# A change to a kernel

A Trainium2 kernel in raw Bass. Each change is traced through the code before it is run; then its result is given, and at the end why.

## The inputs

From the reference program:

~~~python
D_MODEL = 1024
BATCH = 1
SEQ = 256
DEPTH = 1
MIX_WIDTH = D_MODEL
HEAD_DIM = 64
SWA_Q_HEADS = 8
SWA_KV_HEADS = 2
SWA_GROUP = SWA_Q_HEADS // SWA_KV_HEADS
WINDOW = 128
BLOCK = 128
DIFF_HEADS = 4
DIFF_VDIM = 2 * HEAD_DIM
Q_BLOCK = 128
SWA_Q_COLS = SWA_Q_HEADS * HEAD_DIM
SWA_KV_COLS = SWA_KV_HEADS * HEAD_DIM
DIFF_QK_COLS = DIFF_HEADS * 2 * HEAD_DIM
DIFF_V_COLS = DIFF_HEADS * DIFF_VDIM
IN_COLS = SWA_Q_COLS + 2 * SWA_KV_COLS + 2 * DIFF_QK_COLS + DIFF_V_COLS
SWA_OUT = SWA_Q_HEADS * HEAD_DIM
DIFF_OUT = DIFF_HEADS * DIFF_VDIM
MEM_LEN = 256
CROSS_HEADS = 4
CROSS_HEAD_DIM = D_MODEL // CROSS_HEADS
D_FF = 4 * D_MODEL
ROPE_THETA = 10000.0
NORM_EPS = 1e-5
DEPTH_2 = 2
D_FF_2 = 2816
N_EVEN = (DEPTH_2 + 1) // 2
N_ODD = DEPTH_2 // 2
N_ADA = 9
EPS = 1e-6
NEG_INF = -1e30
CONV_WIDTH = 512
CONV_GROUPS = 8
CONV_TAPS = 3
MLA_HEADS = 8
MLA_NOPE = 64
MLA_ROPE = 32
MLA_V = 64
Q_LORA = 256
KV_LORA = 128
HY_IN = 3 * CONV_WIDTH + Q_LORA + KV_LORA + MLA_ROPE
def setup_inputs(seed=0):
    out = dict(first_inputs(seed))
    for name, value in second_inputs(seed + 1).items():
        if name != "x":
            out[name + "_2"] = value
    return out
def setup_inputs(seed=0):
    import zlib
    import numpy as np
    out = dict(_drawn_inputs(seed))
    spreads = {}
    factors = {'g_mix': 3.006,
     'sinks': 7.919,
     'lambda_q1': 3.711,
     'lambda_k2': 8.0,
     'g_diff': 4.324,
     'g_cross': 8.0,
     'g_mem': 8.0,
     'g_mlp': 3.185,
     'g_final': 2.747,
     'norm_g_2': 5.022,
     'final_g_2': 8.43,
     'hy_q_norm_2': 60.353,
     'hy_kv_norm_2': 64.0,
     'nsa_cmp_pe_2': 57.976,
     'nsa_gate_b_2': 64.0,
     'nsa_cmp_w1_2': 3.115}
    for name, (base, spread) in spreads.items():
        noise = np.random.default_rng([zlib.crc32(name.encode()), seed]).standard_normal(out[name].shape)
        drawn = base * np.exp(spread * noise) if base else spread * noise
        out[name] = __import__('jax').numpy.asarray(drawn.astype(out[name].dtype))
    for name, factor in factors.items():
        out[name] = (out[name] * factor).astype(out[name].dtype)
    return out
~~~

## The kernel

This version passes the check below. Parts that the changes do not touch are left out, as marked.

~~~python
import itertools
import math
from contextlib import ExitStack
import numpy as np
import concourse.bass as bass
from concourse import mybir
F32 = mybir.dt.float32
F32R = mybir.dt.float32r
I32 = mybir.dt.int32
ALU = mybir.AluOpType
ACT = mybir.ActivationFunctionType
AX = mybir.AxisListType
P = 128
S = 256
NT = S // P
D = 1024
KC = D // P
# ... lines 18 to 20 left out
HB1, HB2 = 512, 256
N1, N2 = F1 // HB1, F2 // HB2
UNIT = 2048
RING = 3
# ... lines 25 to 30 stand in the diff
C1 = 6.28125
C2 = float(np.floor((TWO_PI - C1) * 2.0 ** 21) / 2.0 ** 21)
C3 = TWO_PI - C1 - C2
PI_LOW = 3.1415925
LAM_INIT = 0.8 - 0.6 * math.exp(0.0)
SWA_SCALE = HD ** -0.5
# ... lines 37 to 43 stand in the diff
    def __init__(self):
        self.who = []
    def add(self, who):
        self.who.append(who)
        return len(self.who) - 1
    def emptied(self, engine, n):
        return sum(engine in w for w in self.who[:n + 1])
# ... lines 51 to 56 left out
class Plan:
    def __init__(self, A):
        self.A = A
# ... lines 60 to 69 left out
        self.left = [None] * KC
# ... lines 71 to 85 left out
        self.ada_open = []
        self.ada_t = None
        self.ada_done = {}
        self.ada_closed = 0
# ... lines 90 to 99 left out
        self.slots.append(dict(n=WIDE if self.wide else RING, zc=self.zc_left))
# ... lines 101 to 105 left out
        last, zc = [None] * WIDE, None
# ... lines 107 to 133 left out
    def linear(self, w, K, N, dst, name, chunk0=0, side=None, tables=False, flush=None, lhs="a",
# ... lines 135 to 138 left out
        wv = w.rearrange("(k p) n -> p k n", p=P)
# ... lines 140 to 142 left out
        for c0, w_, to in blocks:
# ... lines 144 to 177 left out
    def out_begin(self, w, gate=None, k0=0):
        wv = w.rearrange("(k p) n -> p k n", p=P)
        last = self.groups[-1]["g"]
        return dict(w=wv, gate=gate, k0=k0, banks=[2 * ((last + 1 + nb) % 2) for nb in range(2)],
                    taken=[last - 1 + nb for nb in range(2)])
# ... lines 183 to 204 left out
        return dict(acc0=acc0, low=low, host=host, banks=[[o["banks"][nb] + tt for nb in range(2)] for tt in range(NT)], gate=o["gate"])
# ... lines 206 to 251 left out
        return dict(kind="edge_post", edge=st, splits=self.tick(b - 2, b + 1))
# ... lines 253 to 260 left out
        st.update(squares=dict(self.n_squares), rstd=[self.n_rstd - 1, self.n_rstd])
# ... lines 262 to 280 left out
    def gate(self, layer, m):
        self.n_gates += 1
        self.ada_needed(layer, m)
        last = max(self.ada_done[layer, 2 * m + i] for i in range(2))
        self.stage("gate", last=last, t=self.T.add("A"), need=self.x_ready, n=self.n_gates, layer=layer, m=m)
# ... lines 286 to 289 left out
    def o_turn(self, c0, ready, n=None):
# ... lines 291 to 294 left out
    def o_turn_tiles(self, c0, ready, n=None):
# ... lines 296 to 299 left out
    def ada_needed(self, layer, part):
        assert self.ada_closed >= layer * ADA_N + 2 * (part + 1)
    def ada_until(self, units):
        self.ada_room = units
    def ada_unit(self):
        out = []
        for m in list(self.ada_open):
            m["age"] += 1
            out += self.ada_step(m)
        latest = self.ada_open[-1] if self.ada_open else None
        if self.ada_todo and self.ada_room >= 6 and (latest is None or latest["age"] >= self.ada_every[self.ada_n % 2]):
            out += self.ada_start()
        self.ada_room -= 1
        return out
    def ada_step(self, m):
# ... lines 315 to 332 stand in the diff
            m = self.ada_open[0]
            m["age"] += 1
            out += self.ada_step(m)
        return out
    def ada_start(self):
        layer, b = self.ada_todo.pop(0)
        m = dict(layer=layer, b=b, n=self.ada_n, age=0, scores=len(self.groups), norms=self.norm_seen)
        self.ada_n += 1
        self.ada_open.append(m)
        return [("ada_in", dict(m, h=0))]
    def mlp(self, kind, w_up, w_down, n, hb, gate, name):
# ... lines 344 to 347 left out
        def up_unit(j, k0, nk):
            rows = up_v[:, k0:k0 + nk, :]
            if kind == "relu2":
                return self.unit(lambda _: rows[:, :, j * hb:(j + 1) * hb], nk, hb)
            both = rows.rearrange("p a (s f) -> p a s f", s=2)
# ... lines 353 to 356 left out
        def up(i, fills, tts, **kw):
# ... lines 358 to 360 left out
            return ("up", dict(dict(k0=k0, nk=ups[i], u=us[i], fills=fills, tts=tts, cs=range(ups[i]),
# ... lines 362 to 367 left out
        def hid_turn(tt, fills, base):
            t = self.T.add("AD")
            return t, ("hidT", dict(tt=tt, t=t, fill=fills[tt], base=base))
# ... lines 371 to 417 left out
        return dict(acc0=acc0, low=low, host=host, banks=[[2 * tt + nb for nb in range(2)] for tt in range(NT)],
                    gate=gate and (self.n_gates, gate[2]))
    def mlp_tail(self, j, down_unit, downs, t_last, fills, last_base, base, hid_turn):
# ... lines 421 to 424 left out
        if len(downs) == 1:
            before, now = [down_unit(k, 0, downs[0]) for k in (j, j + 1)]
# ... lines 427 to 461 left out
def make_plan(A):
# ... lines 463 to 516 left out
    for layer in range(2):
# ... lines 518 to 557 left out
        else:
# ... lines 559 to 562 left out
            def rows():
                p.turned("w_nsa", 1, ["A"])
                turned.extend(p.keys_turned)
                p.stage("cmp_rows", after=p.last_fill, keys=turned[0])
# ... lines 567 to 633 left out
def attention_turns(p, spec, nest):
    inner = {}
    for i in range(len(spec) + 3):
        if 1 <= i <= len(spec):
            g = spec[i - 1]
            n = (len(g["turn"]) + 3) // 4
            g["rounds"] = [p.T.add("A") for k in range(n)]
# ... lines 641 to 643 left out
        if 2 <= i < len(spec) + 2:
            spec[i - 2]["fill"] = p.U.add("D")
# ... lines 646 to 648 left out
def build(nc, A, out):
    p = make_plan(A)
    ctx = ExitStack()
    with ctx:
        def sb(name, shape, dt=F32):
            return ctx.enter_context(nc.sbuf_tensor(name, [P] + shape, dt))
        def sem(name):
            return ctx.enter_context(nc.semaphore(name))
# ... lines 657 to 662 left out
        aT = sb("aT", [KC, S], F32R)
        aTl = sb("aTl", [KC, S], F32R)
# ... lines 665 to 669 left out
        sp = sb("sp", [2, 1024])
        pT = sb("pT", [2, 8, P])
        tmp = sb("tmp", [2, 512])
# ... lines 673 to 681 stand in the diff
        causal_r = sb("causal_r", [P], F32R)
        band_r = sb("band_r", [S], F32R)
        cmask = sb("cmask", [NT, NC])
        cneg = sb("cneg", [NT, NC])
        prm = sb("prm", [N_PRM])
# ... lines 687 to 693 stand in the diff
        sink = sb("sink", [8])
        nsink = sb("nsink", [8])
        gdiff = sb("gdiff", [1])
# ... lines 697 to 732 left out
        def tbank(n):
            return ps[:, 6 + n % 2, :]
        def sbank(g):
            return ps[:, 2 * (g % 2):2 * (g % 2) + 2, :].rearrange("p a b -> p (a b)")
        w_raw = [sem(f"w_raw{i}") for i in range(RING)]
# ... lines 738 to 743 stand in the diff
        mem_loaded, small_loaded = sem("mem_loaded"), sem("small_loaded")
        prm_loaded, gain_loaded = sem("prm_loaded"), sem("gain_loaded")
        consts_set = sem("consts_set")
        cact_ready, trig_ready, ang_ready = sem("cact_ready"), sem("trig_ready"), sem("ang_ready")
        lam_sums, lam_exps = sem("lam_sums"), sem("lam_exps")
        ss_act, ss_dve, rstd_ready = sem("ss_act"), sem("ss_dve"), sem("rstd_ready")
        root_ready, back_ready = sem("root_ready"), sem("back_root_ready")
        xn_act, xn_dve, xt_ready = sem("xn_act"), sem("xn_dve"), sem("turned_scaled")
        xg_ready, out_act, out_dve = sem("xg_ready"), sem("out_act"), sem("out_dve")
        nhi_ready, nlo_ready = sem("norm_hi_ready"), sem("norm_lo_ready")
        x_ready = sem("x_ready")
        z_roped, v_done, g_done = sem("z_roped"), sem("vector_steps"), sem("pool_steps")
        s_ready, s_taken, m_ready = sem("scores_ready"), sem("scores_taken"), sem("max_ready")
        p_ready, p_mixed, o_stored = sem("probs_ready"), sem("probs_mixed"), sem("o_stored")
        r_ready = sem("act_part_ready")
        dn_ss, dn_r, dn_done = sem("diff_ss"), sem("diff_rstd"), sem("diff_normed")
        gate_kept, gbc_loaded = sem("gate_kept"), sem("gbc_loaded")
        conv_y, conv_hi = sem("conv_y"), sem("conv_hi")
        conv_done, packed, kz_zero = sem("conv_done"), sem("packed"), sem("kz_zero")
        cmp_gathered, masks_set, gdiff_ready = sem("cmp_gathered"), sem("masks_set"), sem("gdiff_ready")
        cmp_r, cmp_rhi, cmp_rlo = sem("cmp_rows"), sem("cmp_rows_hi"), sem("cmp_rows_lo")
        gl_ready, gates_ready, stored = sem("gate_logits"), sem("gates_ready"), sem("stored")
# ... lines 766 to 770 left out
        def wait_emptied(eng, turns, n, j=0):
            n_ = n(j if isinstance(j, int) else 2)
            for who, s in (("A", t_act if turns is T else u_act), ("D", t_dve if turns is T else u_dve)):
# ... lines 774 to 781 left out
        def half(t, tt, h):
# ... lines 783 to 792 left out
        def edge_args(st, c):
# ... lines 794 to 797 left out
            layer, part_ = st["shift"]
# ... lines 799 to 900 left out
        def wait_hi(act, u):
            act.wait_ge(w_raw[u % RING], arrived[u])
            if p.slots[u]["last"] is not None:
# ... lines 904 to 920 left out
                if i:
                    ins.then_inc(w_hi, 1)
        def split_lo(dve, units):
# ... lines 924 to 932 stand in the diff
            for tt in range(NT):
                sy.dma_start(x[:, tt], A["x"][0, tt * P:(tt + 1) * P, :]).then_inc(x_loaded[tt], 16)
            for u, (src, a, b, _) in enumerate(p.units):
# ... lines 936 to 948 left out
            for tt in range(NT):
                for h in range(2):
# ... lines 951 to 954 left out
                    sy.dma_start(out[0, tt * P:(tt + 1) * P, 512 * h:512 * h + 512], half(xn, tt, h)).then_inc(stored, 16)
            sy.wait_ge(stored, 16 * 2 * NT)
        @block.tensor
        def _(pe):
# ... lines 959 to 962 left out
            def turn(t, items, rows=P):
                wait_free(pe, T, lambda j: t)
                for k, (src, col, kp) in enumerate(items):
                    m = src.shape[-1]
                    last = pe.transpose(tbank(t)[0:m, col:col + kp], src, ident[0:kp, 0:kp])
# ... lines 968 to 973 left out
            def params(st):
                pe.wait_ge(consts_set, 2)
                warm(20)
                pe.wait_ge(prm_loaded, 16 * N_PRM_DMA)
                pe.wait_ge(consts_set, N_CONST)
# ... lines 979 to 1027 left out
            def linear(st):
# ... lines 1029 to 1031 left out
                for b, (n0, w, parts, fills, to, post) in enumerate(st["blocks"]):
# ... lines 1033 to 1035 left out
                    for i, tt in order:
# ... lines 1037 to 1039 left out
                        wv, wl = [t.rearrange("p (a b) -> p a b", a=per)[:, :, cols] for t in (hi_of(u), lo_of(u))]
# ... lines 1041 to 1045 left out
                        if to == "conv":
                            for c in range(2):
                                cols = slice((2 * tt + c) * P, (2 * tt + c + 1) * P)
                                for k in range(per):
                                    kc = c0 + k0 + k
                                    hi, lo = lhs[kc]
                                    last = three(bank[:, c * S:(c + 1) * S], wv[:, k, cols], wl[:, k, cols],
                                                 hi[:, kc, :], lo[:, kc, :], i == 0 and k == 0 and c == 0,
                                                 end and k == per - 1 and c == 1)
                        else:
                            for k in range(per):
# ... lines 1057 to 1062 left out
                                last = three(bank[:, 0:w], hi[:, kc, tt * P:(tt + 1) * P],
                                             lo[:, kc, tt * P:(tt + 1) * P], wv[:, k], wl[:, k],
# ... lines 1065 to 1071 left out
                        for what, m in part["ev"]:
                            if what == "ada_out":
                                ada_out(m)
                            elif what == "stage":
                                handle(m)
            def handle(st):
                if st["kind"] in table:
# ... lines 1079 to 1089 stand in the diff
                hb = st["hb"]
                def body(j):
                    for what, e, get in events(st, j):
# ... lines 1093 to 1100 left out
                        elif what == "up":
                            use(lambda j: e["u"])
                            wv, wl = [t.rearrange("p (a b) -> p a b", b=512) for t in (hi_of(e["u"]), lo_of(e["u"]))]
                            for tt in e["tts"]:
                                if e["k0"] == 0:
                                    wait_free(pe, U, lambda j: e["fills"][tt])
                                for c in e["cs"]:
                                    kc = e["k0"] + c
                                    end = kc == KC - 1
                                    if j == 0:
                                        wait_left(st, kc, tt)
                                    last = three(ubank(e["fills"][tt]), aT[:, kc, tt * P:(tt + 1) * P],
                                                 aTl[:, kc, tt * P:(tt + 1) * P], wv[:, c], wl[:, c],
                                                 kc == 0, kc == KC - 1)
# ... lines 1115 to 1118 left out
                        elif what == "down":
                            use(lambda j: e["u"])
                            wait_emptied(pe, T, lambda j: e["t"])
                            wv, wl = [t.rearrange("p (a b) -> p a b", b=D) for t in (hi_of(e["u"]), lo_of(e["u"]))]
# ... lines 1123 to 1269 left out
            def out_part(u, bank, tt, k0, left, start, stop, edge=None):
                use(lambda j: u)
                wv, wl = [t.rearrange("p (a b) -> p a b", b=512) for t in (hi_of(u), lo_of(u))]
# ... lines 1273 to 1286 left out
            def out_rest(st):
# ... lines 1288 to 1291 left out
                for ev in st["ev"]:
                    for what, m in ev:
                        if what == "ada_out":
                            ada_out(m)
            def cmp_hid(st):
                for kv, (u, t) in enumerate(zip(st["units"], st["rounds"])):
# ... lines 1298 to 1300 left out
                    wv, wl = [t.rearrange("p (a b) -> p a b", a=16) for t in (hi_of(u), lo_of(u))]
                    for c in range(16):
                        last = three(tbank(t)[0:32, 0:P], R[kv][:, c, :], Rl[kv][:, c, :], wv[:, c], wl[:, c],
# ... lines 1304 to 1309 left out
            def cmp_out(st):
                for kv, t in enumerate(st["rounds"]):
                    wait_emptied(pe, T, lambda j: st["turned"][kv])
                    wait_free(pe, T, lambda j: t)
                    if kv == 0:
                        last = pe.matmul(tbank(t)[:, 0:2 * NC], w2s[:, 0, :], hidc[:, 0, 0:2 * NC], start=True, stop=True)
                    else:
                        for g in range(2):
                            last = pe.matmul(tbank(t)[0:NC, g * HD:(g + 1) * HD], hidc[:, 1, g * NC:(g + 1) * NC],
                                             w2s[:, 1, 0:HD], start=True, stop=True)
                    last.then_inc(t_ready, 1)
            def gate(st):
                pe.wait_ge(t_dve, T.emptied("D", st["last"]))
                turn(st["t"], [(mod[:, st["layer"], 8 * st["m"]:8 * st["m"] + 8], 0, P)])
            table = dict(params=params, edge=edge, edge_post=edge_post, gate=gate, norm_turn=norm_turn, linear=linear, mlp=mlp, qk1=turns_of, qk_cross=turns_of,
# ... lines 1325 to 1329 left out
        def _(act):
            def rows(dst, r0, n, src):
                act.dma_start(dst[r0:r0 + n], src).then_inc(prm_loaded, 16)
            pr = prm_rows
# ... lines 1334 to 1340 stand in the diff
            rows(pr, G_DIFF, 1, A["g_diff"])
            act.dma_start(pe_rows[0:32, :], A["nsa_cmp_pe_2"][0].rearrange("v (c q) d -> (v c) (q d)", q=2)).then_inc(prm_loaded, 16)
            for l in range(2):
                act.dma_start(ab_rows[0:72, l, :], A["ada_b_2"][l].rearrange("(a b) -> a b", b=P)).then_inc(prm_loaded, 16)
            def edge_squares(st, key, tt, hs=(0, 1)):
                e = st[key]
                for h in hs:
                    src = half(x, tt, h)
# ... lines 1349 to 1359 left out
            def edge_scale(st, tt):
                n = st["x"]["n"]
                act.wait_ge(root_ready, st["root"][tt])
                src = gained(tt, 1) if st["rescale"] else half(x, tt, 1)
                act.activation(half(xn, tt, 1), src, ACT.Copy, scale=rstd[:, n, tt:tt + 1]).then_inc(xn_act, 1)
            def edge_chunk(st, to, c, src):
                scale, shift = edge_args(st, c)
                if shift is None:
# ... lines 1368 to 1373 left out
            def edge_columns(st, tt):
                t0, t1 = st["turns"][tt]
                def chunk(c):
                    return edge_chunk(st, tmp[:, 1, c * P:(c + 1) * P], 4 + c, tbank(t1)[:, c * P:(c + 1) * P])
# ... lines 1378 to 1395 left out
            def edge(st):
                late, b = st.get("late", []), st.get("b")
                if st["last"]:
                    for tt in range(NT):
                        edge_squares(st, "x", tt)
                    for tt, h in ((0, 0), (0, 1), (1, 1)):
                        act.wait_ge(root_ready, st["root"][tt])
                        act.wait_ge(xg_ready, 2 * tt + h + 1)
                        act.activation(half(xn, tt, h), half(z, tt, h), ACT.Copy,
# ... lines 1405 to 1408 left out
                edge_scale(st, 0)
                if st["acc"] is None:
                    edge_squares(st, "x", 1)
# ... lines 1412 to 1418 stand in the diff
                edge_all_squares(st, 1)
                split_hi_half(act, [u for u in late if u > b], 0)
            def edge_post(st):
# ... lines 1422 to 1453 left out
            def ada_load(m):
                if m["scores"]:
                    act.wait_ge(s_ready, m["scores"])
                    act.wait_ge(nlo_ready, m["norms"])
# ... lines 1458 to 1467 stand in the diff
                        handle(post)
                    for part in parts:
                        if not (post and part["end"]):
# ... lines 1471 to 1495 left out
            def mlp(st):
                nk = st["hb"] // P
                def body(j):
                    for what, e, get in events(st, j):
                        if what in ("up", "down"):
                            split_hi(act, e["splits"])
                        if what == "hidT":
                            act.wait_ge(t_ready, e["t"] + 1)
                            act.activation(hT[:, e["base"]:e["base"] + nk, e["tt"] * P:(e["tt"] + 1) * P],
                                           tbank(e["t"])[:, 0:nk * P].rearrange("p (a b) -> p a b", b=P),
                                           ACT.Copy).then_inc(t_act, 1)
                        elif what == "hidP":
                            act.wait_ge(t_ready, e["t"] + 1)
                            act.activation(hT[:, 2 * e["pair"]:2 * e["pair"] + 2, :].rearrange("p a b -> p (a b)"),
                                           tbank(e["t"]), ACT.Copy).then_inc(t_act, 1)
                        elif what == "up" and e["k0"] + e["cs"][-1] == KC - 1:
                            for tt in e["tts"]:
# ... lines 1513 to 1518 left out
                                else:
                                    act.activation(part(tt)[:, 0:HB2], bank[:, 0:HB2], ACT.Silu).then_inc(r_ready, 1)
# ... lines 1521 to 1557 left out
            def probs_out(g):
                for r, t in enumerate(g["rounds"]):
                    m = len(g["turn"][4 * r:4 * r + 4])
                    act.wait_ge(t_ready, t + 1)
                    act.activation(pT[:, g["g"] % 2, 4 * r:4 * r + m, :].rearrange("p a b -> p (a b)"),
                                   tbank(t)[:, 0:m * P], ACT.Copy).then_inc(t_act, 1)
# ... lines 1564 to 1596 left out
            def cmp_hid(st):
                for kv, t in enumerate(st["rounds"]):
                    split_hi(act, st["splits"][kv])
                    act.wait_ge(t_ready, t + 1)
                    act.activation(hid_rows[0:32, kv, :], tbank(t)[0:32, 0:P], ACT.Silu).then_inc(t_act, 1)
            def gate(st):
# ... lines 1603 to 1605 left out
                act.activation(grow[0:8, :], tbank(st["t"])[0:8, 0:P], ACT.Copy).then_inc(t_act, 1)
# ... lines 1607 to 1614 left out
        def _(dve):
# ... lines 1616 to 1623 left out
            def params(st):
                r0, r1 = st["rounds"]
                dve.wait_ge(t_ready, r0 + 1)
                dve.tensor_copy(prm[:, :], tbank(r0)[:, 0:N_PRM]).then_inc(t_dve, 1)
                dve.wait_ge(t_ready, r1 + 1)
                dve.tensor_copy(prm2[:, :], tbank(r1)[:, 0:176]).then_inc(t_dve, 1)
# ... lines 1630 to 1637 left out
            def edge_sum(st, tt, nb):
                acc, xs = st["acc"], half(x, tt, nb)
                if acc["gate"]:
                    dve.wait_ge(v_done, gated[tt, nb])
                    dve.tensor_tensor(xs, half(xn, tt, nb), xs, ALU.add).then_inc(x_ready, 1)
                    return
                dve.wait_ge(acc_done, acc["acc0"] + 2 * tt + nb + 1)
                dve.tensor_tensor(xs, ACC[:, acc["banks"][tt][nb], :], xs, ALU.add).then_inc(x_ready, 1)
                if st["rescale"] and tt == 0:
                    edge_gain_first(st, tt, nb)
            def edge_gain_first(st, tt, nb):
                dve.wait_ge(gain_loaded, 16)
                dve.wait_ge(x_ready, st["added"][tt][nb])
                dve.tensor_tensor(gained(tt, nb), half(x, tt, nb), gbc[:, 512 * nb:512 * nb + 512], ALU.mult).then_inc(x_ready, 1)
# ... lines 1652 to 1654 left out
            def edge_rescale(st, tt):
                n = st["g"]["n"]
                dve.wait_ge(back_ready, tt + 1)
                for h in range(2):
                    dve.tensor_scalar(half(x, tt, h), gained(tt, h), rstd[:, n, tt:tt + 1], None, ALU.mult).then_inc(x_ready, 1)
            def edge_scale(st, tt):
# ... lines 1661 to 1663 left out
                dve.tensor_scalar(half(xn, tt, 0), src, rstd[:, n, tt:tt + 1], None, ALU.mult).then_inc(xn_dve, 1)
# ... lines 1665 to 1669 left out
            def edge_q0(st, tt):
# ... lines 1671 to 1680 left out
                ins.then_inc(t_dve, 1)
                for k in range(2):
                    edge_low(st, k, 2 * k, 2, tt)
            def edge_last(st):
# ... lines 1685 to 1691 left out
                dve.tensor_scalar(half(xn, 1, 0), half(z, 1, 0), rstd[:, st["x"]["n"], 1:2], None, ALU.mult).then_inc(out_dve, 1)
            def edge_gain(st, tt, h):
                dve.wait_ge(gain_loaded, 32)
                dve.wait_ge(x_ready, st["added"][tt][h])
                dve.tensor_tensor(half(z, tt, h), half(x, tt, h), gain[:, 512 * h:512 * h + 512], ALU.mult).then_inc(xg_ready, 1)
            def edge(st):
# ... lines 1698 to 1700 left out
                if st["mod"]:
                    layer, k = st["mod"]
                    dve.wait_ge(t_dve, T.emptied("D", st["mod_last"]))
# ... lines 1704 to 1740 left out
            def split_lo_part(u, i):
# ... lines 1742 to 1744 left out
                ins = dve.tensor_tensor(lo_of(u)[:, c], raw_of(u)[:, c], hi_of(u)[:, c].bitcast(F32), ALU.subtract)
# ... lines 1746 to 1759 left out
            def tables():
                dve.wait_ge(small_loaded, 16 * N_SMALL)
                for i in range(2):
                    link(dve.tensor_tensor(lam2[:, i, :], lamb[:, 2 * i, :], lamb[:, 2 * i + 1, :], ALU.mult))
                    dve.tensor_reduce(lam[:, 2 + i:3 + i], lam2[:, i, :], AX.X, ALU.add).then_inc(lam_sums, 1)
# ... lines 1765 to 1768 left out
                dve.tensor_scalar(gdiff[:, :], prm[:, G_DIFF:G_DIFF + 1], 1.0 - LAM_INIT, None, ALU.mult).then_inc(gdiff_ready, 1)
# ... lines 1770 to 1780 left out
            def norm_split(st):
# ... lines 1782 to 1794 left out
                for r, t in enumerate(st["rounds"]):
# ... lines 1796 to 1799 left out
                    for c in range(m):
                        k = 2 * r + c
                        k += st["col0"]
                        ins = dve.tensor_scalar(tmp[:, (st["lo0"] + r) % 2, c * S:(c + 1) * S],
                                                tbank(t)[:, c * S:(c + 1) * S], prm[:, i + k:i + k + 1], None, ALU.mult)
                        if c < m - 1:
                            continue
                        ins.then_inc(t_dve, 1)
# ... lines 1808 to 1811 left out
            def rope(x1, x2, cos, sin, shape, last):
# ... lines 1813 to 1817 left out
                return [lambda: step(dve.tensor_tensor(t1, x1, cos, ALU.mult)),
# ... lines 1819 to 1822 left out
                        lambda: last(dve.tensor_tensor(x2, t1, t3, ALU.add))]
# ... lines 1824 to 1834 left out
                n_roped[0] += 1
                ins.then_inc(z_roped, 1)
                dve.wait_ge(z_roped, n_roped[0])
            def ada_terms(m):
# ... lines 1839 to 1862 stand in the diff
                    dve.wait_ge(trig_ready, 1)
                    wait_emptied(dve, U, lambda j: st["side"])
                    jobs = rope_first()
                for n0, w, parts, fills, to, post in st["blocks"]:
                    if post:
                        handle(post)
                    for part in parts:
# ... lines 1870 to 1873 left out
                        for what, m in part["ev"]:
                            if what == "ada_q":
                                ada_terms(m)
                        for what, m in part["ev"]:
                            if what == "ada_out":
                                ada_out(m)
# ... lines 1880 to 1885 left out
            def mlp(st):
                nk = st["hb"] // P
                def body(j):
                    for what, e, get in events(st, j):
                        if what in ("up", "down") and not e.get("later"):
                            split_lo(dve, e["splits"])
                        if what == "hidT":
                            to, k0 = slice(e["tt"] * P, (e["tt"] + 1) * P), e["base"]
                            dve.wait_ge(t_act, T.emptied("A", e["t"]))
                            dve.tensor_tensor(hTl[:, k0:k0 + nk, to], tbank(e["t"])[:, 0:nk * P].rearrange("p (a b) -> p a b", b=P),
                                              hT[:, k0:k0 + nk, to].bitcast(F32), ALU.subtract).then_inc(t_dve, 1)
                        elif what == "hidP":
                            hi, lo = [t[:, 2 * e["pair"]:2 * e["pair"] + 2, :].rearrange("p a b -> p (a b)") for t in (hT, hTl)]
                            dve.wait_ge(t_act, T.emptied("A", e["t"]))
                            dve.tensor_tensor(lo, tbank(e["t"]), hi.bitcast(F32), ALU.subtract).then_inc(t_dve, 1)
                        elif what == "up" and e["k0"] + e["cs"][-1] == KC - 1:
                            for tt in e["tts"]:
                                dve.wait_ge(r_ready, st["r0"] + NT * j + tt + 1)
                                bank = ubank(e["fills"][tt])
                                if st["mlp"] == "relu2":
                                    ins = dve.scalar_tensor_tensor(hid(tt), bank, 0.0, part(tt), ALU.max, ALU.mult)
                                else:
                                    ins = dve.tensor_tensor(hid(tt)[:, 0:HB2], bank[:, HB2:2 * HB2],
# ... lines 1909 to 1917 left out
            def turns_of(st):
                for t, dst in zip(st["rounds"], transposes(st)[1]):
                    if "D" in T.who[t]:
# ... lines 1921 to 1923 left out
                        ins.then_inc(t_dve, 1)
            def o_T(st):
                for r, t in enumerate(st["rounds"]):
# ... lines 1927 to 1929 left out
                    if st["ready"] == "diff":
                        dve.wait_ge(gdiff_ready, 1)
                        ins = dve.scalar_tensor_tensor(aTl[to], bank, gdiff[:, 0:1], aT[to].bitcast(F32), ALU.mult, ALU.subtract)
                    else:
                        ins = dve.tensor_tensor(aTl[to], bank, aT[to].bitcast(F32), ALU.subtract)
                    ins.then_inc(t_dve, 1)
            def smax(g, prev):
# ... lines 1937 to 1939 left out
                if prev is not None and not g["psum"]:
                    dve.wait_ge(t_ready, prev["rounds"][-1] + 1)
# ... lines 1942 to 1953 left out
                else:
                    dve.tensor_tensor(s_, ps_, mask.unsqueeze(1).broadcast_to([P, nh, s_.shape[2]]),
                                      ALU.add).then_inc(s_taken, 1)
# ... lines 1957 to 1964 left out
                if kind == "swa":
# ... lines 1966 to 1968 left out
                    ins = dve.tensor_tensor(dsk[:, b, 0, :], sink[:, h0:h0 + 4], negm[:, b, 0:4], ALU.add)
                ins.then_inc(m_ready, 1)
            def after(g):
# ... lines 1972 to 1985 left out
                if kind == "diff":
# ... lines 1987 to 1989 left out
                    for i in range(2):
# ... lines 1991 to 1993 left out
                        ins = dve.scalar_tensor_tensor(p0, p0, rinv[:, b, 2 * i:2 * i + 1], p1, ALU.mult, ALU.add)
# ... lines 1995 to 2004 left out
            def o_out(g):
# ... lines 2006 to 2022 left out
                if to is not o:
                    dve.wait_ge(u_dve, U.emptied("D", f))
                    dve.tensor_tensor(o, o, to, ALU.add).then_inc(o_stored, 1)
# ... lines 2026 to 2046 left out
            def diff_sums(st):
# ... lines 2048 to 2051 left out
                dve.tensor_reduce(dss[:, 0, 4 * tt:4 * tt + 4], tmp[:, tt, :].rearrange("p (h d) -> p h d", d=P),
                                  AX.X, ALU.add).then_inc(dn_ss, 1)
# ... lines 2054 to 2096 left out
            def cmp_rows(st):
                wait_emptied(dve, U, lambda j: st["after"])
                dve.tensor_tensor(gates[:, :, :], z[:, :, 1792:1840], gateb[:, :].unsqueeze(1).broadcast_to([P, NT, 48]),
                                  ALU.add).then_inc(gl_ready, 1)
                wait_emptied(dve, T, lambda j: st["keys"])
                for kv in range(2):
# ... lines 2103 to 2109 left out
                    dve.tensor_tensor(blocks, blocks, prm2[:, 144 + 16 * kv:160 + 16 * kv].unsqueeze(2).broadcast_to(
                        [P, 16, 2 * NC]), ALU.add).then_inc(cmp_r, 1)
# ... lines 2112 to 2119 left out
            def cmp_turn(st):
                for kv, t in enumerate(st["rounds"]):
                    dve.wait_ge(t_ready, t + 1)
                    dve.tensor_copy(hidc[:, kv, :], tbank(t)[:, 0:32]).then_inc(t_dve, 1)
            def cmp_out(st):
                for kv, t in enumerate(st["rounds"]):
                    bank = tbank(t)
# ... lines 2127 to 2138 left out
                    ins.then_inc(t_dve, 1)
# ... lines 2140 to 2142 left out
            table = dict(edge=edge, edge_post=edge_post, norm_stats=norm_stats, norm_rows=norm_rows, norm_split=norm_split,
# ... lines 2144 to 2151 left out
        def _(pool):
# ... lines 2153 to 2155 left out
            def const(ins, wait=False):
                n_set[0] += 1
                ins.then_inc(consts_set, 1)
                if wait:
                    pool.wait_ge(consts_set, n_set[0])
# ... lines 2161 to 2167 stand in the diff
            const(pool.memset(cmask[:, :, :], 1.0), True)
            const(pool.affine_select(out=causal[:, P:S], in_=causal[:, P:S], compare_op=ALU.is_ge, fill=NEG, base=0,
                                     pattern=[[-1, P]], channel_multiplier=1))
            const(pool.affine_select(out=band[:, P:S], in_=band[:, P:S], compare_op=ALU.is_ge, fill=NEG, base=0,
                                     pattern=[[-1, P]], channel_multiplier=1))
            const(pool.affine_select(out=band[:, 0:P], in_=band[:, 0:P], compare_op=ALU.is_gt, fill=NEG, base=0,
                                     pattern=[[1, P]], channel_multiplier=-1))
            for tt in range(NT):
                const(pool.affine_select(out=cmask[:, tt, :], in_=cmask[:, tt, :], compare_op=ALU.is_ge, fill=0.0,
                                         base=tt * P - 31, pattern=[[-16, NC]], channel_multiplier=1), tt == 1)
            const(pool.tensor_scalar(cneg[:, :, :], cmask[:, :, :], -1.0, -NEG, ALU.add, ALU.mult))
            const(pool.memset(kz[:, :, :], 0.0))
            const(pool.memset(kcz[:, :, :], 0.0), True)
            assert n_set[0] == N_CONST
# ... lines 2182 to 2186 left out
            def root(st, tt):
                e = st["x"]
                m = ms[:, 0, tt:tt + 1]
                if st["rescale"]:
                    g, v = st["g"], ms[:, 1, tt:tt + 1]
                    pool.wait_ge(ss_act, g["squares"][tt][1])
                    g_step(pool.tensor_scalar(v, ss[:, g["n"], tt, 0:1], ss[:, g["n"], tt, 1:2], g["eps"], ALU.add, ALU.add))
                    g_step(pool.tensor_scalar(m, v, e["eps"], ss[:, e["n"], tt, 0:1], ALU.mult, ALU.add))
                pool.wait_ge(ss_act, e["squares"][tt][1])
                other = m if st["rescale"] else ss[:, e["n"], tt, 0:1]
                g_step(pool.tensor_scalar(ms[:, 0, tt:tt + 1], ss[:, e["n"], tt, 1:2], other, 0.0 if st["rescale"] else e["eps"],
                                          ALU.add, ALU.add))
# ... lines 2199 to 2209 left out
            small(sink[:, :], A["sinks"][0].partition_broadcast(P))
            small(gateb[:, :], A["nsa_gate_b_2"][0].partition_broadcast(P))
            for i in range(2):
# ... lines 2213 to 2218 stand in the diff
                    pool.wait_ge(squares, st["squares"][who])
                    g_step(pool.tensor_scalar(ms[:, n % 2, tt:tt + 1], ss[:, n, tt, 0:1], 1.0 / st["width"],
                                              st["eps"], ALU.mult, ALU.add))
# ... lines 2222 to 2227 left out
            def turns_less(c):
                g_step(pool.tensor_scalar(flat(kc_), flat(kk), -c, None, ALU.mult))
                g_step(pool.tensor_tensor(flat(ang), flat(kc_), flat(ang), ALU.add))
            def tables():
                pool.wait_ge(small_loaded, 16 * N_SMALL)
# ... lines 2233 to 2238 left out
                for k in range(2):
                    n = g_count(pool.tensor_scalar(flat(kk[:, k]), flat(ang[:, k]), 1 / TWO_PI, 0.25 if k == 0 else 0.0, ALU.mult, ALU.add))
                pool.wait_ge(g_done, n)
                g_step(pool.tensor_scalar(flat(kk), flat(kk), MAGIC, None, ALU.add))
                g_step(pool.tensor_scalar(flat(kk), flat(kk), -MAGIC, None, ALU.add))
                for c in (C1, C2):
                    turns_less(c)
                g_step(pool.tensor_scalar(flat(ang[:, 0]), flat(ang[:, 0]), math.pi / 2, None, ALU.add))
# ... lines 2247 to 2308 left out
    A = {name: nc.dram_tensor("in_" + name, a.shape, mybir.dt.from_np(a.dtype), kind="ExternalInput").ap()
         for name, a in arrays.items()}
# ... lines 2311 to 2314 left out
~~~

## The check

Each version is built for the chip and then run in the instruction-level simulator with its race detector on. The run must end, and the outputs must be finite and agree with the reference within bounds. A version can fail by a data race, a semaphore race, a deadlock, NaN or inf, wrong values, a read of memory that it has not written, or a refusal by the build. The simulator fills memory that was never written with NaN and refuses most reads of bytes that still belong to an earlier tile. The race detector takes semaphore waits and drains, with what follows from them, as order. Queue order serves between TensorE's matmuls and transposes, except in the row-tile case below; on another engine it does not order a compute instruction's write after an earlier compute instruction's read, whatever the distance. It also counts as data races, when nothing orders them, two engines on one PSUM bank and 32-partition quadrant, reads included; two matmuls from different row tiles of one tiling mode into one bank and quadrant; and two Pool instructions in which different Q7 cores both read or both write the same 16 partitions, the cores being counted from each operand's start partition. A wait on an engine's compute instruction covers its earlier compute instructions. Most reads of SBUF or PSUM bytes last written under another tensor's name are refused, padding included.

## Change 1, to the kernel above

~~~diff
--- before.py
+++ after.py
@@ -25,6 +25,7 @@
 WIDE = RING + 1
 ADA_W = 512
 ADA_N = 9 * D // ADA_W
+AK = 2 * KC
 NEG = -1e30
 MAGIC = 1.5 * 2.0 ** 23
 TWO_PI = 2.0 * math.pi
@@ -37,7 +38,7 @@
 CROSS_SCALE = 256 ** -0.5
 MLA_SCALE = 96 ** -0.5
 NC = (S - 32) // 16 + 1
-G_MIX, G_CROSS, G_MEM, G_MLP, NORM_G, C_COL, Q_NORM, KV_NORM, CONV_W = 0, 8, 16, 24, 32, 80, 88, 90, 91
+G_MIX, G_CROSS, G_MEM, G_MLP, NORM_G, C_COL, Q_NORM, KV_NORM, CONV_W = 0, 8, 16, 24, 32, 80, 96, 98, 99
 G_DIFF = CONV_W + 12
 N_PRM = G_DIFF + 1
 class Turns:
@@ -315,18 +316,17 @@
         if m["age"] == 1:
             return [("ada_in", dict(m, h=1))]
         if 2 <= m["age"] <= 5:
-            return [("ada_q", dict(m, q0=2 * (m["age"] - 2), prev=self.ada_t))]
-        if 7 <= m["age"] <= 8:
-            return self.ada_out(m, m["age"] - 7)
+            return [("ada_q", dict(m, q0=4 * (m["age"] - 2), prev=self.ada_t))]
+        if m["age"] == 7:
+            return self.ada_out(m)
         return []
-    def ada_out(self, m, half):
+    def ada_out(self, m):
         t = self.T.add("D")
         self.ada_t = t
-        if half:
-            self.ada_open.remove(m)
-            self.ada_closed += 1
-            self.ada_done[m["layer"], m["b"]] = t
-        return [("ada_out", dict(m, half=half, t=t))]
+        self.ada_open.remove(m)
+        self.ada_closed += 1
+        self.ada_done[m["layer"], m["b"]] = t
+        return [("ada_out", dict(m, t=t))]
     def ada_flush(self):
         out = []
         while self.ada_open:
@@ -673,9 +673,8 @@
         gbc = sb("gbc", [D])
         prow = sb("prow", [4, P])
         prm_rows, ab_rows, pe_rows = prow[:, 0, :], prow[:, 1:3, :], prow[:, 3, :]
-        asum = prow[:, :, :].rearrange("p a b -> p (a b)")
+        asum = prow[:, :, :].rearrange("p a b -> p (a b)")[:, 0:ADA_W // 2]
         ident = sb("ident", [P])
-        ones = sb("ones", [P])
         causal = sb("causal", [S])
         band = sb("band", [S])
         ident_r = sb("ident_r", [P], F32R)
@@ -687,7 +686,8 @@
         prm2 = sb("prm2", [176])
         mod = sb("mod", [2, 72])
         msc = sb("msc", [3, 8])
-        cact = sb("cact", [KC])
+        cact = sb("cact", [AK])
+        halves = sb("halves", [2])
         lamb = sb("lamb", [4, HD])
         lam2 = sp[:, 0, 256:256 + 2 * HD].rearrange("p (a b) -> p a b", b=HD)
         lam = sb("lam", [4])
@@ -738,6 +738,7 @@
         w_hi, w_lo, w_used, acc_done = sem("w_hi"), sem("w_lo"), sem("w_used"), sem("acc_done")
         ada_loaded, ada_sum = [sem(f"ada_loaded{i}") for i in range(2)], sem("ada_sum")
         ada_mid = sem("ada_terms")
+        halves_set = sem("halves_set")
         t_ready, t_act, t_dve = sem("t_ready"), sem("t_act"), sem("t_dve")
         u_ready, u_act, u_dve = sem("u_ready"), sem("u_act"), sem("u_dve")
         x_loaded = [sem(f"x_loaded{i}") for i in range(NT)]
@@ -924,9 +925,9 @@
             for u in units:
                 dve.wait_ge(w_hi, u + 1)
                 dve.tensor_tensor(lo_of(u), raw_of(u), hi_of(u).bitcast(F32), ALU.subtract).then_inc(w_lo, 1)
-        araw = [t.rearrange("p a b -> p (a b)").rearrange("p (a b) -> p a b", b=ADA_W)
+        araw = [t.rearrange("p a b -> p (a b)").rearrange("p (a b) -> p a b", b=ADA_W // 2)
                 for t in (qT[:, :, :], pT[:, :, :, :].rearrange("p a b c -> p (a b) c"))]
-        N_PRM_DMA, N_SMALL, N_CONST = 13, 14, 15
+        N_PRM_DMA, N_SMALL, N_CONST = 14, 14, 14
         block = ctx.enter_context(nc.Block())
         @block.sync
         def _(sy):
@@ -1079,11 +1080,12 @@
                     table[st["kind"]](st)
             def ada_out(m):
                 t = m["t"]
+                if m["n"] == 0:
+                    pe.wait_ge(halves_set, 4)
                 pe.wait_ge(ada_sum, m["n"] + 1)
                 wait_free(pe, T, lambda j: t)
                 for c in range(2):
-                    k = 2 * m["half"] + c
-                    last = pe.matmul(tbank(t)[:, c:c + 1], asum[:, k * P:(k + 1) * P], ones[:, 0:1],
+                    last = pe.matmul(tbank(t)[:, 2 * c:2 * c + 2], asum[:, c * P:(c + 1) * P], halves[:, :],
                                      start=True, stop=True)
                 last.then_inc(t_ready, 1)
             def mlp(st):
@@ -1334,7 +1336,8 @@
             for r0, name in ((G_MIX, "g_mix"), (G_CROSS, "g_cross"), (G_MEM, "g_mem"), (G_MLP, "g_mlp")):
                 rows(pr, r0, 8, A[name][0].rearrange("(a b) -> a b", b=P))
             rows(pr, NORM_G, 48, A["norm_g_2"].rearrange("l i (a b) -> (l i a) b", b=P))
-            rows(pr, C_COL, 8, A["c_2"][0].rearrange("(a b) -> a b", b=P))
+            for h in range(2):
+                rows(pr[:, 64 * h:64 * h + 64], C_COL, AK, A["c_2"][0].rearrange("(a b) -> a b", b=64))
             rows(pr, Q_NORM, 2, A["hy_q_norm_2"][0].rearrange("(a b) -> a b", b=P))
             rows(pr, KV_NORM, 1, A["hy_kv_norm_2"])
             rows(pr, CONV_W, 12, A["hy_conv_w_2"][0].rearrange("k (a b) -> (k a) b", b=P))
@@ -1412,7 +1415,7 @@
                     split_hi(act, late)
                     edge_columns(st, 0)
                     act.wait_ge(t_dve, 1)
-                    act.activation(cact[:, :], prm[:, C_COL:C_COL + KC], ACT.Silu).then_inc(cact_ready, 1)
+                    act.activation(cact[:, :], prm[:, C_COL:C_COL + AK], ACT.Silu).then_inc(cact_ready, 1)
                     return
                 split_hi(act, [u for u in late if u <= b])
                 edge_columns(st, 0)
@@ -1458,10 +1461,12 @@
                 if m["n"] and m["h"]:
                     act.wait_ge(ada_sum, m["n"])
                 elif m["n"]:
-                    act.wait_ge(ada_mid, (KC - 1) * (m["n"] - 1) + 5)
-                h, c0 = m["h"], m["b"] * ADA_W
-                wv = A["ada_w_2"][m["layer"]].rearrange("(k p) n -> p k n", p=P)
-                act.dma_start(araw[h], wv[:, 4 * h:4 * h + 4, c0:c0 + ADA_W]).then_inc(ada_loaded[h], 16)
+                    act.wait_ge(ada_mid, (AK - 1) * (m["n"] - 1) + KC + 1)
+                h = m["h"]
+                wv = A["ada_w_2"][m["layer"]].rearrange("(k p) n -> p k n", p=64)
+                for i in range(2):
+                    c0 = m["b"] * ADA_W + i * (ADA_W // 2)
+                    act.dma_start(araw[h][64 * i:64 * i + 64], wv[:, KC * h:KC * h + KC, c0:c0 + ADA_W // 2]).then_inc(ada_loaded[h], 16)
             def linear(st):
                 for n0, w, parts, fills, to, post in st["blocks"]:
                     if post:
@@ -1839,24 +1844,25 @@
                 n = m["n"]
                 if n == 0 and m["q0"] == 0:
                     dve.wait_ge(cact_ready, 1)
-                for q in range(m["q0"], m["q0"] + 2):
-                    w, c = araw[q // 4][:, q % 4, :], cact[:, q:q + 1]
-                    if q % 4 == 0:
-                        dve.wait_ge(ada_loaded[q // 4], 16 * (n + 1))
+                for q in range(m["q0"], m["q0"] + 4):
+                    w, c = araw[q // KC][:, q % KC, :], cact[:, q:q + 1]
+                    if q % KC == 0:
+                        dve.wait_ge(ada_loaded[q // KC], 32 * (n + 1))
                     if q == 0:
                         ins = dve.tensor_scalar(w, w, c, None, ALU.mult)
                     else:
-                        before = araw[(q - 1) // 4][:, (q - 1) % 4, :]
-                        dve.wait_ge(ada_mid, (KC - 1) * n + q)
-                        if q == KC - 1 and m["prev"] is not None:
+                        before = araw[(q - 1) // KC][:, (q - 1) % KC, :]
+                        dve.wait_ge(ada_mid, (AK - 1) * n + q)
+                        if q == AK - 1 and m["prev"] is not None:
                             dve.wait_ge(t_ready, m["prev"] + 1)
-                        ins = dve.scalar_tensor_tensor(asum if q == KC - 1 else w, w, c, before, ALU.mult, ALU.add)
-                    ins.then_inc(ada_sum if q == KC - 1 else ada_mid, 1)
+                        ins = dve.scalar_tensor_tensor(asum if q == AK - 1 else w, w, c, before, ALU.mult, ALU.add)
+                    ins.then_inc(ada_sum if q == AK - 1 else ada_mid, 1)
             def ada_out(m):
                 dve.wait_ge(t_ready, m["t"] + 1)
-                c = 4 * m["b"] + 2 * m["half"]
-                dve.tensor_tensor(mod[:, m["layer"], c:c + 2], tbank(m["t"])[:, 0:2],
-                                  prm2[:, c + 72 * m["layer"]:c + 72 * m["layer"] + 2], ALU.add).then_inc(t_dve, 1)
+                c, c2 = 4 * m["b"], 4 * m["b"] + 72 * m["layer"]
+                dve.tensor_tensor(mod[:, m["layer"], c:c + 4].rearrange("p (h c) -> p c h", c=2),
+                                  tbank(m["t"])[:, 0:4].rearrange("p (c h) -> p c h", h=2),
+                                  prm2[:, c2:c2 + 4].rearrange("p (h c) -> p c h", c=2), ALU.add).then_inc(t_dve, 1)
             def linear(st):
                 jobs = []
                 if st["side"] is not None:
@@ -2161,7 +2167,6 @@
             const(pool.memset(ident[:, :], 0.0), True)
             const(pool.affine_select(out=ident[:, :], in_=ident[:, :], compare_op=ALU.not_equal, fill=1.0, base=0,
                                      pattern=[[-1, P]], channel_multiplier=1))
-            const(pool.memset(ones[:, :], 1.0))
             const(pool.memset(mhalf[:, :], -0.5))
             const(pool.memset(causal[:, :], 0.0))
             const(pool.memset(band[:, :], 0.0))
@@ -2213,6 +2218,10 @@
                 small(w2s[:, 0, i * HD:(i + 1) * HD], A["nsa_cmp_w2_2"][0, 0])
             small(w2s[:, 1, 0:HD], A["nsa_cmp_w2_2"][0, 1])
             pool.dma_start(gbc[:, :], A["g_final"].partition_broadcast(P)).then_inc(gain_loaded, 16)
+            for h in range(2):
+                for i in range(2):
+                    pool.memset(halves[64 * i:64 * i + 64, h:h + 1], float(h == i)).then_inc(halves_set, 1)
+                    pool.wait_ge(halves_set, 2 * h + i + 1)
             def rms(st):
                 n = st["n"]
                 for tt, (who, squares) in enumerate((("A", ss_act), ("D", ss_dve))):
~~~

### Trace

1. The hunks in order.
- Constants: `AK = 16`. `C_COL` takes 16 rows, so `Q_NORM`, `KV_NORM`, `CONV_W` become 96, 98, 99, `G_DIFF` 111 and `N_PRM` 112.
- Plan: `ada_q` gets `q0=4*(age-2)`. One `ada_out` at age 7 replaces two, so there is one T turn per block.
- Buffers: `asum` is the first 256 columns of `prow`, `ones` goes, `cact` is [16], `halves` [2] is new, and so is semaphore `halves_set`.
- `araw` is viewed with rows of 256. `N_PRM_DMA` is 14 and `N_CONST` 14.
- PE `ada_out`: a wait on `halves_set`, then two matmuls, each 2 columns wide.
- ACT: two `c_2` row loads, a wider Silu, and two DMAs per `ada_load` with a new `ada_mid` threshold.
- DVE: 16 terms, and a 4-column `ada_out` through permuted views.
- Pool: the `ones` memset goes; four `halves` memsets with waits arrive.

2. Parameter rows. Are all 112 rows written before the transpose? Rows 0–31 come from four gains, 32–79 from `norm_g_2`, 80–95 from `c_2`, 96–97, 98, 99–110 (3*512/128 = 12) and 111. Each `c_2` load is [16, 64] into `pr[80:96, 64h:64h+64]`, from 1024 = 16*64, so both column halves are filled. The DMAs number 4+1+2+1+1+1+1+1+2 = 14, and PE waits `16 * N_PRM_DMA`. After the transpose, `prm[p, 80+k]` is c[64k + p%64]. Silu reads `C_COL:C_COL + AK`, columns 80–95, after `t_dve` 1, which follows the copy of round r0. The exact transpose call is left out, but the DVE copy uses `N_PRM`.

3. Load layout. `araw` has 2048 elements in pT (2*8*128), now 8 rows of 256; the qT shape is left out, but its earlier view was indexed as four rows of 512, the same bytes. Each DMA has destination [64, 8, 256] and source `wv[:, 8h:8h+8, c0:c0+256]`, also [64, 8, 256], since 1024 = 16*64. Partition 64i+p of term k holds w[64k+p, 512b+256i+col]. Multiplying by `cact[:, k]` pairs it with silu(c[64k+p]) in both halves.

4. Do the load waits still count right? Each half is filled by two DMAs of 16, and DVE waits `32 * (n + 1)`: 32 for n=0, 64 for n=1, 1152 for n=35. The two DMAs share a semaphore, but only the full total is waited for. An early count from the next block would need its load to start sooner, and that load waits for DVE terms that follow the current wait. So the total cannot be met by the wrong increments.

5. Refill against reads. Each block gives `ada_mid` 15 increments (q=0..14), and q=15 increments `ada_sum`. The last read of `araw[0]` is by q=8, as `before = araw[0][:, 7]`; its increment is the 9th. ACT waits `15*(n-1) + 9`, which is 9 for n=1 and 24 for n=2. For h=1 it waits `ada_sum >= n`, which is q=15 of block n-1, the last reader of `araw[1]`.

6. Term chain. Term q waits `ada_mid >= 15n + q`: q=1 waits 1, q=8 waits 8, q=15 waits 15 for n=0; for n=1, q=1 waits 16. Each is the increment of term q-1, so the same-engine read after write is ordered. Ages 2, 3, 4, 5 cover q 0–3, 4–7, 8–11, 12–15. The `ada_loaded` waits fall at q=0 and q=8, ages 2 and 4, where loads were planned at ages 0 and 1.

7. Can q=15 overwrite `asum` while PE reads it for the former block? It waits `t_ready >= prev + 1`, where `prev` is the latest `ada_out` turn. Block m starts when the latest has age at least `ada_every`, so m's age 5 is the former's age `every`+5. That reaches 7 for every >= 2; the former second half at age 8 needed every >= 3. The single earlier output makes this looser. For n=0 `prev` is None, but DVE's `params` already waited both transposing rounds of `prow`.

8. PE output. `asum[:, c*P:(c+1)*P]` is [128,128] F32 and `halves` [128,2] F32; results go to tbank columns 2c and 2c+1. Does the second `start=True` harm the first result? The Trainium skill's PSUM page says such a start clears bits over the bank but not data; no accumulation follows, so columns 0–1 survive. Column 2c+h at row m is block output 256h + 128c + m, chunk 2h+c.

9. DVE output. The PSUM view `(c h) -> p c h` reads 2c+h; `mod` and `prm2` under `(h c) -> p c h` use 2h+c. All three are [P,2,2] and agree with step 8. Only one tensor input lies in PSUM, and the output is fp32 in SBUF. `c2 = 4b + 72*layer` is the former bias index. `t_dve` now rises once per turn, matching one `T.add("D")`; `ada_done` holds that turn for `gate`. The sole remaining turn also closes the block, so `ada_needed` still counts one per block.

10. `halves` in Pool. Each memset covers 64 partitions and one column; all four quadrants of (h, i) are written before value 4, and PE waits `halves_set, 4` at n=0. Cores count from the operand's start, so a start at 64 puts cores 0–3 on partitions 64–127, which earlier full memsets gave to cores 4–7. Is that unordered? The last const, `kcz`, waits for all 14 increments, and `pool.wait_ge(halves_set, 2 * h + i + 1)` follows each memset: waits 1, 2, 3, 4. Later Pool work starts after 4. That line orders both sides.

11. Removed `ones`: it carried no wait, and the const waits use `n_set[0]`; the count drops from 15 to 14 with the constant. No printed line still reads `ones` or `m["half"]`; lines left out cannot be checked. Space shrinks: 512 bytes go against 8+32+32 added.

12. Attention's later writes to qT and reads of pT, and the values of `ada_every`, are in lines left out. The printed `ada_sum` still rises once per block, when all terms are done, so a wait on it would keep its meaning.

13. Weighing: no fault is found. The riskiest new access is the pair of Pool memsets starting at partition 64, closed by the wait after each memset; next is the refill of `araw[0]`, closed by `(AK - 1) * (m["n"] - 1) + KC + 1`. The forecast is a pass, with the unseen users of qT and pT as remaining risk.

Verdict before the run: it passes the check (chance of passing: 88 in 100).

### Result

The version passed the check. It also gave the right result on a Trainium2 chip.

## Why change 1 passed

A near version failed with a data race:

~~~text
RaceCondition: Serialization hazard (Pool instruction with Q7 core 0 writing SBUF partitions 64-79 then Pool instruction with Q7 core 4 writing SBUF partitions 64-79): the earlier instruction is Pool instruction #11 and engine Pool is only synchronized with Pool instructions through #9 when the current instruction issues; two Q7 cores both reading, or both writing, the same 16 SBUF partitions at the same time can corrupt data and hang the Pool engine (seen on trn2 hardware). Make the Pool engine wait for the earlier instruction's completion before it issues the current one.
Earlier instruction:
[cut]
~~~

From that version to this one:

~~~diff
--- before.py
+++ after.py
@@ -676,5 +676,4 @@
         asum = prow[:, :, :].rearrange("p a b -> p (a b)")[:, 0:ADA_W // 2]
         ident = sb("ident", [P])
-        ones = sb("ones", [P])
         causal = sb("causal", [S])
         band = sb("band", [S])
@@ -740,4 +739,5 @@
         ada_loaded, ada_sum = [sem(f"ada_loaded{i}") for i in range(2)], sem("ada_sum")
         ada_mid = sem("ada_terms")
+        halves_set = sem("halves_set")
         t_ready, t_act, t_dve = sem("t_ready"), sem("t_act"), sem("t_dve")
         u_ready, u_act, u_dve = sem("u_ready"), sem("u_act"), sem("u_dve")
@@ -928,5 +928,5 @@
         araw = [t.rearrange("p a b -> p (a b)").rearrange("p (a b) -> p a b", b=ADA_W // 2)
                 for t in (qT[:, :, :], pT[:, :, :, :].rearrange("p a b c -> p (a b) c"))]
-        N_PRM_DMA, N_SMALL, N_CONST = 14, 14, 18
+        N_PRM_DMA, N_SMALL, N_CONST = 14, 14, 14
         block = ctx.enter_context(nc.Block())
         @block.sync
@@ -1081,4 +1081,6 @@
             def ada_out(m):
                 t = m["t"]
+                if m["n"] == 0:
+                    pe.wait_ge(halves_set, 4)
                 pe.wait_ge(ada_sum, m["n"] + 1)
                 wait_free(pe, T, lambda j: t)
@@ -2166,8 +2168,4 @@
             const(pool.affine_select(out=ident[:, :], in_=ident[:, :], compare_op=ALU.not_equal, fill=1.0, base=0,
                                      pattern=[[-1, P]], channel_multiplier=1))
-            const(pool.memset(ones[:, :], 1.0))
-            const(pool.memset(halves[:, :], 0.0), True)
-            for h in range(2):
-                const(pool.memset(halves[64 * h:64 * h + 64, h:h + 1], 1.0))
             const(pool.memset(mhalf[:, :], -0.5))
             const(pool.memset(causal[:, :], 0.0))
@@ -2221,4 +2219,8 @@
             small(w2s[:, 1, 0:HD], A["nsa_cmp_w2_2"][0, 1])
             pool.dma_start(gbc[:, :], A["g_final"].partition_broadcast(P)).then_inc(gain_loaded, 16)
+            for h in range(2):
+                for i in range(2):
+                    pool.memset(halves[64 * i:64 * i + 64, h:h + 1], float(h == i)).then_inc(halves_set, 1)
+                    pool.wait_ge(halves_set, 2 * h + i + 1)
             def rms(st):
                 n = st["n"]
~~~

The easiest place to break was the fill of `halves`. The writes with i = 1 start at partition 64, and Pool's Q7 cores are counted from that start, so core 0 writes partitions 64–79. A full-height memset gives the same partitions to core 4. The message states the rule: Pool must wait for the earlier instruction to complete before it issues the other.

The near version wrote `const(pool.memset(halves[64 * h:64 * h + 64, h:h + 1], 1.0))` with no wait, and `const(pool.memset(mhalf[:, :], -0.5))` came next. The message's order, core 0 then core 4 on partitions 64–79, fits that pair. It does not name the tensors, so the pair is likely.

In this version `const(pool.memset(kcz[:, :, :], 0.0), True)` holds Pool until all 14 constants are done. Then `pool.wait_ge(halves_set, 2 * h + i + 1)` follows each of the four memsets, with values 1, 2, 3, 4. So each partition-64 write is ordered against its neighbours on both sides. PE reads `halves` only after `pe.wait_ge(halves_set, 4)`.

The recycled load buffers hold too: `(AK - 1) * (m["n"] - 1) + KC + 1` is 9 for n = 1, the increment of term q = 8, the last reader of `araw[0]`.

The trace in hindsight. The forecast was right. Step 10 decided it: it counted the cores from partition 64 and found the wait on each side; the near version lacked the one after its partition-64 memset. Step 5's refill thresholds 9 and 24 recount correctly, as do the 14 parameter DMAs and 1152 for n = 35. Step 2 rested on an unprinted transpose call, step 3 on the qT shape, step 7 on the values of `ada_every`, and step 12 on the other users of qT and pT. The pass settles those doubts for this build under the check; the right result on the chip was a separate run.

To carry over. When a Pool memset starts at a partition other than 0, count the Q7 cores from that start. Then check for a completion wait or a drain between it and any other Pool instruction in which a different core writes those same 16 partitions.
